# A change to a kernel

A Trainium2 kernel in raw Bass for eight cores. Each change is traced through the code before it is run; then its result is given, and at the end why.

## The inputs

From the reference program:

~~~python
D_MODEL = 2048
BATCH = 1
SEQ = 512
DEPTH = 1
N_MEM = 256
HEAD_DIM = 128
GDN_HEADS = 8
SB_HEADS = 4
MEM_HEADS = 4
GDN_WIDTH = GDN_HEADS * HEAD_DIM
SB_WIDTH = SB_HEADS * HEAD_DIM
MEM_WIDTH = MEM_HEADS * HEAD_DIM
MIX_WIDTH = GDN_WIDTH + SB_WIDTH + MEM_WIDTH
IN_COLS = 4 * GDN_WIDTH + 2 * GDN_HEADS + 3 * SB_WIDTH + MEM_WIDTH
CONV_WIDTH = 4
GDN_CHUNK = 64
SB_BLOCK = 128
PEER_HEADS = 8
PEER_N_KEYS = 128
PEER_N_EXPERTS = PEER_N_KEYS * PEER_N_KEYS
PEER_TOPK = 16
PEER_D_HALF = 128
PEER_D_QUERY = 2 * PEER_D_HALF
PEER_TOKEN_BLOCK = 128
DEEPNORM_ALPHA = (2 * DEPTH) ** 0.25
DEEPNORM_BETA = (8 * DEPTH) ** -0.25
LN_EPS = 1e-5
RMS_EPS = 1e-6
kernel_name = 'hybrid_gdn_stickbreak_mem_peer_deepnorm'
_drawn_inputs = setup_inputs
def setup_inputs(seed: int = 0) -> dict:
    key = jax.random.key(seed)
    ks = jax.random.split(key, 32)
    f32 = jnp.float32
    L = DEPTH
    def nrm(k, shape, scale):
        return jax.random.normal(k, shape, f32) * scale
    def gain(k, shape):
        return 1.0 + 0.02 * jax.random.normal(k, shape, f32)
    def bias(k, shape):
        return 0.02 * jax.random.normal(k, shape, f32)
    dt = jnp.exp(jax.random.uniform(ks[6], (L, GDN_HEADS), f32, math.log(1e-3), math.log(1e-1)))
    return {
        'x': nrm(ks[0], (BATCH, SEQ, D_MODEL), 1.0),
        'mem': nrm(ks[1], (BATCH, N_MEM, D_MODEL), 1.0),
        'ln_emb_w': gain(ks[2], (D_MODEL,)),
        'ln_emb_b': bias(ks[3], (D_MODEL,)),
        'w_in': nrm(ks[4], (L, D_MODEL, IN_COLS), D_MODEL ** -0.5),
        'conv_w': nrm(ks[5], (L, CONV_WIDTH, 3 * GDN_WIDTH), CONV_WIDTH ** -0.5),
        'a_log': jnp.log(jax.random.uniform(ks[7], (L, GDN_HEADS), f32, 1.0, 16.0)),
        'dt_bias': dt + jnp.log(-jnp.expm1(-dt)),
        'gdn_norm_w': gain(ks[8], (L, HEAD_DIM)),
        'sb_norm_w': gain(ks[9], (L, SB_WIDTH)),
        'mem_norm_w': gain(ks[10], (L, MEM_WIDTH)),
        'ln_mem_w': gain(ks[11], (L, D_MODEL)),
        'ln_mem_b': bias(ks[12], (L, D_MODEL)),
        'w_mem_kv': nrm(ks[13], (L, D_MODEL, 2 * MEM_WIDTH), D_MODEL ** -0.5),
        'w_out': nrm(ks[14], (L, MIX_WIDTH, D_MODEL), MIX_WIDTH ** -0.5 * DEEPNORM_BETA),
        'ln1_w': gain(ks[15], (L, D_MODEL)),
        'ln1_b': bias(ks[16], (L, D_MODEL)),
        'peer_wq': nrm(ks[17], (L, D_MODEL, PEER_HEADS * PEER_D_QUERY), D_MODEL ** -0.5),
        'peer_keys1': nrm(ks[18], (L, PEER_N_KEYS, PEER_D_HALF), PEER_D_HALF ** -0.5),
        'peer_keys2': nrm(ks[19], (L, PEER_N_KEYS, PEER_D_HALF), PEER_D_HALF ** -0.5),
        'peer_u': nrm(ks[20], (L, PEER_N_EXPERTS, D_MODEL), D_MODEL ** -0.5),
        'peer_v': nrm(ks[21], (L, PEER_N_EXPERTS, D_MODEL), DEEPNORM_BETA),
        'ln2_w': gain(ks[22], (L, D_MODEL)),
        'ln2_b': bias(ks[23], (L, D_MODEL)),
    }
def setup_inputs(seed=0):
    import zlib
    import numpy as np
    out = dict(_drawn_inputs(seed))
    spreads = {}
    factors = {'gdn_norm_w': 3.017,
     'sb_norm_w': 3.048,
     'mem_norm_w': 2.969,
     'ln2_w': 2.826,
     'ln2_b': 2.879}
    for name, (base, spread) in spreads.items():
        noise = np.random.default_rng([zlib.crc32(name.encode()), seed]).standard_normal(out[name].shape)
        drawn = base * np.exp(spread * noise) if base else spread * noise
        out[name] = __import__('jax').numpy.asarray(drawn.astype(out[name].dtype))
    for name, factor in factors.items():
        out[name] = (out[name] * factor).astype(out[name].dtype)
    return out
~~~

## The kernel

This version passes the check below. Parts that the changes do not touch are left out, as marked.

~~~python
from contextlib import ExitStack, contextmanager
import numpy as np
import concourse.bass as bass
from concourse import mybir
F32 = mybir.dt.float32
F32R = mybir.dt.float32r
U32 = mybir.dt.uint32
ALU = mybir.AluOpType
ACT = mybir.ActivationFunctionType
AX_X = mybir.AxisListType.X
CORES = 8
P = 128
T = 512
OWN = T // CORES
FIRST_OWN = T - OWN
TB = T // P
LAST = TB - 1
D = 2048
KD = D // P
M = 256
MB = M // P
GH, SH, MH = 8, 4, 4
HEADS = GH + SH + MH
TAPS = 4
PAD = TAPS - 1
LEVELS = 7
PH, KEYS, TOPK = 8, 128, 16
# ... lines 28 to 31 left out
UNIT = 2048
COLS = 512
DB = D // COLS
KQ = UNIT // COLS
# ... lines 36 to 46 left out
U_Q, U_K, U_V, U_Z = range(4)
UNITS_MEM, UNITS_ATT, UNITS_GDN, UNITS_OUT, UNITS_Q = 2 * MH, 4 * SH, 4 * GH, DB * HEADS // KQ, 2 * PH
EARLY_HEADS = [*range(GH, HEADS), *range(GH - 1)]
EARLY_BLOCKS = DB * len(EARLY_HEADS)
# ... lines 51 to 53 left out
ATT0 = UNITS_MEM
GDN0 = ATT0 + UNITS_ATT
OUT0 = GDN0 + UNITS_GDN
# ... lines 57 to 63 stand in the diff
SLOT += [RAW + n for n in range(LATE_RAW)]
# ... lines 65 to 75 stand in the diff
def over_columns(col):
# ... lines 77 to 81 left out
class Chain:
    def __init__(self, eng, sem):
        self.eng, self.sem, self.n = eng, sem, 0
# ... lines 85 to 87 left out
    def wait(self):
        self.eng.wait_ge(self.sem, self.n)
# ... lines 90 to 102 left out
class Core:
    def __init__(self, nc, ctx, dram):
# ... lines 105 to 117 left out
        self.raw = sb("w_raw", [P, RAW, UNIT])
        self.bank = ctx.enter_context(nc.psum_tensor("bank", [P, 8, 512], F32))
        self.s_loaded = [sem(f"w_loaded{r}") for r in range(RAW + LATE_RAW)]
        self.s_hi, self.s_lo, self.s_rest = sem("w_hi_done"), sem("w_lo_done"), sem("w_lo_rest_done")
        self.s_split_used, self.s_plain_used = sem("w_split_used"), sem("w_plain_used")
        self.s_ln1, self.s_out = sem("ln1_params_loaded"), sem("out_written")
    def open_activations(self, ctx):
        def sb(name, shape, dt=F32):
            return ctx.enter_context(self.nc.sbuf_tensor(name, shape, dt))
        self.act_hi, self.act_lo = sb("act_hi", [P, KD, T], F32R), sb("act_lo", [P, KD, T], F32R)
        self.act_own = sb("act_own", [P, KD, PAD + OWN])
        self.o_parts = sb("o_parts", [P, HEADS, 2, OWN], F32R)
        self.w_hi, self.w_lo = (sb(n, [P, 2, UNIT], F32R) for n in ("w_hi", "w_lo"))
    def open_memory(self, ctx):
        self.mk, self.mv = (ctx.enter_context(self.nc.sbuf_tensor(n, [P, MH, M], F32)) for n in ("mk", "mv"))
    def open_late_slots(self, ctx):
        self.late_raw = ctx.enter_context(self.nc.sbuf_tensor("late_raw", [P, LATE_RAW, UNIT], F32))
    def slot(self, c):
        n = SLOT[c]
        return self.raw[:, n, :] if n < RAW else self.late_raw[:, n - RAW, :]
    def ln1_params(self):
        return [self.slot(Q0 + 2 + i) for i in range(2)]
    def source(self, c):
# ... lines 141 to 144 left out
        if c < OUT0:
            return self.dram["w_gdn"][c - GDN0]
        if c < Q0:
            return self.dram["w_out"][c - OUT0]
        return self.dram["peer_wq"][c - Q0]
    def wait_slot(self, sp, c):
        before = EARLIER[c][-1:]
        if before and IS_SPLIT[before[0]]:
            self.wait_split(sp, before[0])
        elif before:
            sp.wait_ge(self.s_plain_used, ORDER[before[0]] + 1)
    def load_unit(self, sp, c):
        self.wait_slot(sp, c)
        sp.dma_start(self.slot(c), self.source(c)).then_inc(self.s_loaded[SLOT[c]], 16)
    def wait_loaded(self, eng, c):
# ... lines 160 to 166 stand in the diff
    def split_hi(self, act, c):
        n = ORDER[c]
        self.wait_loaded(act, c)
        if OUT0 < c < Q0:
            act.wait_ge(self.s_split_used, max(ORDER[OUT0], n + 1 - MIX_SLOTS))
        elif n >= 2:
            act.wait_ge(self.s_split_used, n - 1)
        act.activation(self.parts(c)[0], self.slot(c), ACT.Copy).then_inc(self.s_hi, 1)
    def split_lo(self, eng, c):
# ... lines 176 to 188 stand in the diff
        w_hi, w_lo = self.parts(c)
        for m in range(*part):
            k, term = divmod(m, 3)
            if m == 0:
                self.wait_split(pe, c)
            w = (w_lo if term == 2 else w_hi)[:, k * P:(k + 1) * P]
            x = (lo if term == 1 else hi)[:, k, :]
            mm = pe.matmul(out, w, x, start=(m == 0), stop=(m == SPLIT_MM - 1))
            if m == SPLIT_MM - 1:
                mm.then_inc(self.s_split_used, 1)
    def project_plain(self, pe, out, c, x, part=(0, PLAIN_MM)):
        for k in range(*part):
            if k == 0:
                self.wait_loaded(pe, c)
            mm = pe.matmul(out, self.slot(c)[:, k * P:(k + 1) * P], x[:, k, :], start=(k == 0), stop=(k == PLAIN_MM - 1))
            if k == PLAIN_MM - 1:
                mm.then_inc(self.s_plain_used, 1)
def constants(core):
    nc = core.nc
    with phase(nc) as ctx:
# ... lines 209 to 211 left out
        def _(pool):
# ... lines 213 to 218 left out
            pool.affine_select(out=core.ident[:, :], in_=core.ident[:, :], compare_op=ALU.not_equal, fill=1.0,
                               base=0, pattern=[[-1, P]], channel_multiplier=1).then_inc(cut, 1)
            pool.affine_select(out=core.tri_le[:, :], in_=core.tri_le[:, :], compare_op=ALU.is_ge, fill=0.0,
                               base=0, pattern=[[1, P]], channel_multiplier=-1).then_inc(cut, 1)
            pool.affine_select(out=core.tri_ge[:, :], in_=core.tri_ge[:, :], compare_op=ALU.is_ge, fill=0.0,
                               base=0, pattern=[[-1, P]], channel_multiplier=1).then_inc(cut, 1)
            for n, shift in enumerate((-OWN, 0, OWN)):
                if n:
                    pool.wait_ge(cut, 3 + n)
                pool.affine_select(out=core.both[:, :], in_=core.both[:, :], compare_op=ALU.not_equal, fill=1.0,
                                   base=shift, pattern=[[-1, P]], channel_multiplier=1).then_inc(cut, 1)
class LayerNorm:
# ... lines 231 to 233 left out
        self.core, self.slots = core, slots
# ... lines 235 to 240 left out
    def statistics(self, dve, chain, n, x):
        for q in range(DB):
            chain.mark(dve.bn_stats(self.stats[:, n % self.slots, q, :], x[:, q * COLS:(q + 1) * COLS]))
# ... lines 244 to 261 left out
    def center(self, dve, out, x, weight, rows=P):
        dve.scalar_tensor_tensor(out=out, in0=x, scalar=self.mean_var[0:rows, 0, 0:1], in1=weight,
                                 op0=ALU.subtract, op1=ALU.mult).then_inc(self.s_scaled, 1)
# ... lines 265 to 268 left out
    def weigh(self, eng, n, x, weight):
        eng.wait_ge(self.s_scaled, n + 1)
        eng.tensor_tensor(x, x, weight, ALU.mult).then_inc(self.s_weighed, 1)
    def add_bias(self, eng, n, x, bias, signal):
        eng.wait_ge(self.s_weighed, n + 1)
        eng.tensor_tensor(x, x, bias, ALU.add).then_inc(signal, 1)
def embed(core):
# ... lines 276 to 279 left out
    with phase(nc) as ctx:
# ... lines 281 to 284 left out
        mem_hi, mem_lo = sb("mem_hi", [P, KD, M], F32R), sb("mem_lo", [P, KD, M], F32R)
# ... lines 286 to 304 left out
        def _(sp):
# ... lines 306 to 327 left out
            for c in range(len(tiles), UNITS_MEM):
# ... lines 329 to 332 left out
            for c in range(UNITS_MEM, UNITS_MEM + RAW):
# ... lines 334 to 381 left out
        def slots(n, q):
            kind, b = tiles[n]
            hi, lo = (core.act_hi, core.act_lo) if kind == "x" else (mem_hi, mem_lo)
            return [a[:, 4 * q:4 * q + 4, b * P:(b + 1) * P] for a in (hi, lo)]
        @block.scalar
        def _(act):
# ... lines 388 to 397 left out
            def copy(c):
                act.wait_ge(core.s_split_used, ORDER[c] + 1)
# ... lines 400 to 415 left out
        def _(dve):
# ... lines 417 to 423 left out
            def low_parts(n):
                for q in range(4):
                    u = 4 * n + q
                    dve.wait_ge(s_t_hi, u + 1)
                    hi, lo = slots(n, q)
                    dve.tensor_tensor(lo, blocks(turned(n, q)), hi.bitcast(F32), ALU.subtract).then_inc(s_t_lo, 1)
            def center(n):
                dve.wait_ge(s_spread, 1)
                dve.scalar_tensor_tensor(out=row(n), in0=row(n), scalar=ln_mem.mean_var[:, n, 0:1], in1=mem_weight,
                                         op0=ALU.subtract, op1=ALU.mult).then_inc(s_centered, 1)
# ... lines 434 to 467 left out
def attention(core):
    nc, dram = core.nc, core.dram
    bank = core.bank
    with phase(nc) as ctx:
# ... lines 472 to 483 left out
        before, not_before = sb("before", [P, OWN]), sb("not_before", [P, OWN])
# ... lines 485 to 498 left out
        def unit(s, u):
            return ATT0 + 4 * s + u
# ... lines 501 to 607 left out
        def _(act):
            act.preload_act_table_set("natural_log_exp_and_others")
            def copied(c, dst, src, signal, scale=1.0):
                act.wait_ge(core.s_split_used if IS_SPLIT[c] else core.s_plain_used, ORDER[c] + 1)
# ... lines 612 to 621 left out
            for s in range(SH):
                copied(unit(s, U_SQ), sq[:, :], SQ_PS, s_sq, SCALE)
                if s:
                    take_turned(s - 1)
                copied(unit(s, U_MQ), mq[:, :], MQ_PS, s_mq, SCALE)
                copied(unit(s, U_SK), sk[:, :], SK_PS, s_sk)
# ... lines 628 to 637 left out
                core.split_hi(act, unit(s + 1, U_SK) if s + 1 < SH else GDN0 + U_K)
                act.wait_ge(s_arg_masked, s + 1)
                act.activation(z[:, :, :], z[:, :, :], ACT.Exp).then_inc(s_att, 1)
                copied(unit(s, U_SV), sv[:, :], SV_PS, s_sv)
                core.split_hi(act, unit(s + 1, U_SV) if s + 1 < SH else GDN0 + U_V)
            take_turned(SH - 1)
        @block.vector
        def _(dve):
# ... lines 646 to 658 left out
            def weigh(s):
                dve.wait_ge(s_turned, s + 1)
                for kind, head in ((MEM, GH + SH + s), (STICK, GH + s)):
                    hi, lo = core.o_parts[:, head, 0, :], core.o_parts[:, head, 1, :]
                    w = norm_w[:, 2 * s + kind:2 * s + kind + 1]
                    dve.tensor_scalar(hi, OT_PS[:, kind, :], w, None, ALU.mult).then_inc(s_ot, 1)
                    dve.wait_ge(s_ot, 4 * s + 2 * kind + 1)
                    dve.scalar_tensor_tensor(out=lo, in0=OT_PS[:, kind, :], scalar=w, in1=hi.bitcast(F32), op0=ALU.mult,
                                             op1=ALU.subtract).then_inc(s_ot, 1)
            dve.wait_ge(s_g_split, 1)
            dve.tensor_tensor(wg_parts[:, :, 1, :], wg[:, :, :], wg_parts[:, :, 0, :].bitcast(F32), ALU.subtract).then_inc(s_g_split, 1)
            dve.wait_ge(s_params, 16)
            for s in range(SH):
# ... lines 672 to 688 left out
                dve.tensor_tensor(z[:, :, :], z[:, :, :], AFTER_PS, ALU.subtract).then_inc(s_arg, 1)
# ... lines 690 to 692 left out
        def _(pool):
# ... lines 694 to 696 left out
            core.split_lo(pool, unit(0, U_SK))
            pool.tensor_tensor(before[:, :], core.tri_le[:, P - OWN:P], core.ident[:, P - OWN:P], ALU.subtract).then_inc(s_const, 1)
# ... lines 699 to 701 left out
            core.split_lo(pool, unit(0, U_SV))
            for s in range(SH):
# ... lines 704 to 707 left out
                core.split_lo(pool, unit(s + 1, U_SK) if s + 1 < SH else GDN0 + U_K)
                pool.wait_ge(s_arg, s + 1)
                pool.tensor_tensor(z[:, LAST, :], z[:, LAST, :], not_before[:, :], ALU.add).then_inc(s_arg_masked, 1)
                core.split_lo(pool, unit(s + 1, U_SV) if s + 1 < SH else GDN0 + U_V)
            power(SH - 1)
def delta_net(core):
    nc, dram = core.nc, core.dram
    bank = core.bank
    Q, K, V, Z = U_Q, U_K, U_V, U_Z
    with phase(nc) as ctx:
# ... lines 718 to 721 left out
        TOP = LEVELS - 1
        level_mask = sb("level_mask", [P, TOP, P])
# ... lines 724 to 727 left out
        pre_q, pre_z, pre_kv = sb("pre_q", [P, PAD + OWN]), sb("pre_z", [P, OWN]), sb("pre_kv", [P, 2, PAD + T])
        y_q, y_z, y_kv = sb("y_q", [P, OWN]), sb("y_z", [P, OWN]), sb("y_kv", [P, 2, T])
        th, sq_q, sq_k = sb("th", [P, T]), sb("squares_q", [P, OWN]), sb("squares_k", [P, T])
        beta_row = blocks(sq_k[:, :])
        log_run = sb("log_run", [P, T])
        decay, decay_le, exp_run = sb("decay", [P, T]), sb("decay_le", [P, OWN]), sb("exp_run", [P, OWN])
# ... lines 734 to 737 left out
        low_t, qk_t, q_run = sb("low_t", [P, T]), sb("qk_t", [P, OWN]), sb("q_run", [P, OWN])
        inv, inv_t = sb("inv", [P, T]), sb("inv_t", [P, T])
        k_beta, k_end, v_beta = sb("k_beta", [P, T]), sb("k_end", [P, T]), sb("v_beta", [P, T])
        w_t, v_new, state = sb("w_t", [P, T]), sb("v_new", [P, T]), sb("state", [P, P])
# ... lines 742 to 765 left out
        block = ctx.enter_context(nc.Block())
# ... lines 767 to 773 stand in the diff
            return gate_cols[:, :, k, :].rearrange("p h b -> p b h")
# ... lines 775 to 781 left out
        in_own = slice(FIRST_OWN, T)
        PRE = {Q: pre_q[:, :], K: pre_kv[:, 0, :], V: pre_kv[:, 1, :], Z: pre_z[:, :]}
        Y = {Q: y_q[:, :], K: y_k, V: y_v, Z: y_z[:, :]}
        WIDE = {Q: OWN, K: T, V: T, Z: OWN}
        PROJ_PS = {Q: bank[:, 0, 0:PAD + OWN], K: bank[:, 1, :], V: bank[:, 0, :], Z: bank[:, 1, 0:OWN]}
        COPY_TO = {Q: pre_q[:, :], K: pre_kv[:, 0, PAD:PAD + T], V: pre_kv[:, 1, PAD:PAD + T], Z: pre_z[:, :]}
        QK_PS, O_PS, OT_PS = bank[:, 4, 0:OWN], bank[0:OWN, 4, P:2 * P], bank[:, 4, 2 * P:2 * P + OWN]
        def load_runs(eng, h):
            rows = dram["run_rows"].rearrange("(b h) p -> h b p", h=GH)[h]
            eng.dma_start(log_run[:, :].rearrange("p (b n) -> p b n", b=TB), rows.partition_broadcast(P)).then_inc(s_log_run, 16)
        @block.sync
        def _(sp):
# ... lines 794 to 802 left out
            for c in range(GDN0 + RAW, Q0 + 2):
                core.load_unit(sp, c)
            for i, (tile, name) in enumerate(zip(core.ln1_params(), ("ln1_w", "ln1_b"))):
                core.wait_slot(sp, Q0 + 2 + i)
                sp.dma_start(tile, dram[name].partition_broadcast(P)).then_inc(core.s_ln1, 16)
            for c in range(Q0 + 4, Q0 + RAW - 1):
                core.load_unit(sp, c)
        @block.tensor
        def _(pe):
# ... lines 812 to 814 left out
            def turn_keys(h):
                pe.wait_ge(s_y[K], h + 1)
# ... lines 817 to 824 left out
            def project(h, u, part=None):
                if part is None or part[0] == 0:
                    before = {Q: (V, h), K: (Z, h), V: (Q, h + 1), Z: (K, h + 1)}[u]
                    if before[1]:
                        pe.wait_ge(s_copied[before[0]], before[1])
                if u in (K, V):
                    core.project_split(pe, PROJ_PS[u], unit(h, u), core.act_hi, core.act_lo, part or (0, SPLIT_MM))
                else:
                    x = core.act_own[:, :, :] if u == Q else core.act_own[:, :, PAD:PAD + OWN]
                    core.project_plain(pe, PROJ_PS[u], unit(h, u), x, part or (0, PLAIN_MM))
            def interleaved(wide, narrow):
                order = []
                for m in range(SPLIT_MM):
                    order.append((wide, m))
                    n, odd = divmod(m - PLAIN_START, 2)
                    if not odd and 0 <= n < PLAIN_MM:
# ... lines 841 to 850 stand in the diff
                    else:
# ... lines 852 to 864 stand in the diff
                pe.wait_ge(s_partial, d + 1)
                pe.matmul(bank[:, OUT_BANK[d], :], core.both[:, :], core.h1[:, d * COLS:(d + 1) * COLS], start=True, stop=False)
            stream = [(h, u, m) for h in range(1, GH) for u, m in interleaved(K, Q) + interleaved(V, Z)]
            done = [0]
            def fill(n):
                for i in range(done[0], done[0] + n):
                    if i < len(stream):
                        h, u, m = stream[i]
                        project(h, u, (m, m + 1))
                    else:
                        mix(i - len(stream))
                done[0] += n
            def turn_outputs(h):
                pe.wait_ge(s_on, h + 1)
# ... lines 879 to 885 stand in the diff
                    mm = pe.matmul(chunk(bank[:, 5, :], n), chunk(y_k, n), chunk(y_k, n), start=True, stop=True)
# ... lines 887 to 889 left out
                mm.then_inc(s_turned_v, 1)
# ... lines 891 to 901 stand in the diff
                                mm = pe.matmul(chunk(bank[:, 2, :], n), chunk(low_t, n), chunk(inv, n), start=True, stop=True)
# ... lines 903 to 909 stand in the diff
                                mm = pe.matmul(chunk(bank[:, 5, :], n), chunk(prod, n), chunk(inv_t, n), start=True, stop=True)
                            else:
# ... lines 912 to 918 stand in the diff
                                mm = pe.transpose(chunk(bank[:, 3, :], n), chunk(inv_t, n), core.ident[:, :])
                            else:
                                mm = pe.transpose(quarter(bank[:, 3, :], n, 0), quarter(inv_t, n, 0), core.ident[0:P // 2, 0:P // 2])
# ... lines 922 to 928 stand in the diff
                    mm = pe.matmul(chunk(bank[:, 6, :], n), chunk(k_beta, n), chunk(inv_t, n), start=True, stop=True)
                mm.then_inc(s_w_mm, 1)
                for n in range(TB):
# ... lines 932 to 938 left out
                        mm = pe.matmul(chunk(bank[:, 7, :], n), chunk(w_t, n), state[:, :], start=False, stop=True)
# ... lines 940 to 959 stand in the diff
                for part in range(2):
# ... lines 961 to 963 left out
            project(0, K, (SPLIT_MM // 4, SPLIT_MM))
# ... lines 965 to 969 left out
            project(0, V)
# ... lines 971 to 973 left out
            broadcast_betas(0)
# ... lines 975 to 981 stand in the diff
            fold(DB - 1)
        @block.scalar
        def _(act):
            def take(h, u):
                c = unit(h, u)
                act.wait_ge(core.s_split_used if IS_SPLIT[c] else core.s_plain_used, ORDER[c] + 1)
# ... lines 988 to 991 left out
            def tanh_z(h):
                act.wait_ge(s_y[V], h + 1)
# ... lines 994 to 1016 left out
                act.activation(w_t[:, :], bank[:, 6, :], ACT.Copy, scale=-1.0).then_inc(s_w, 1)
# ... lines 1018 to 1024 stand in the diff
                take(h + 1, Q)
                take(h + 1, K)
                core.split_hi(act, later(h, K))
                tanh(h + 1, Q)
                tanh(h + 1, K)
                take(h + 1, Z)
                take(h + 1, V)
                core.split_hi(act, later(h, V))
                exp_of_runs(h + 1)
                take_w(h)
# ... lines 1035 to 1040 stand in the diff
            act.wait_ge(s_g_in, 32)
            act.activation(a_log[:, :], a_log[:, :], ACT.Exp).then_inc(s_g_act, 1)
# ... lines 1043 to 1055 left out
            take(0, K)
            core.split_hi(act, unit(1, K))
            tanh(0, K)
            square(0)
            take(0, V)
            core.split_hi(act, unit(1, V))
            exp_of_runs(0)
            exp_of_decays(0)
            tanh(0, V)
# ... lines 1065 to 1068 left out
        def _(dve):
            chain = Chain(dve, s_chain)
            def conv(h, x, some):
                if some[0] == 0:
                    dve.wait_ge(s_copied[x], h + 1)
                for tap in some:
# ... lines 1075 to 1089 left out
            def decays(h):
                dve.wait_ge(s_log_run, 16 * (h + 1))
                dve.wait_ge(s_exp_run, h + 1)
                chain.link(dve.tensor_tensor(blocks(decay[:, :]), blocks(log_run[:, :]), over_columns(column(G_RUN, h)), ALU.subtract))
# ... lines 1094 to 1120 left out
            def apply_gate(h):
# ... lines 1122 to 1125 left out
                else:
                    hi, lo = core.o_parts[:, h, 0, :], core.o_parts[:, h, 1, :]
                    chain.link(dve.scalar_tensor_tensor(out=y_z[:, :], in0=OT_PS, scalar=norm_w[:, 0:1], in1=y_z[:, :],
# ... lines 1129 to 1138 stand in the diff
                dve.wait_ge(s_beta_b, h + 1)
                dve.tensor_tensor(low_t[:, :], low_t[:, :], bank[:, 3, :], ALU.mult).then_inc(s_low, 1)
                for lv in range(LEVELS):
                    if lv == 0:
# ... lines 1143 to 1151 stand in the diff
                        dve.tensor_tensor(blocks(k_beta[:, :]), blocks(bank[:, 6, :]), over_columns(now[:, C_BETA_EXP, :]), ALU.mult).then_inc(s_taken, 1)
                    else:
                        dve.wait_ge(s_prod_mm, (LEVELS - 1) * h + lv)
                        if lv < TOP:
                            dve.tensor_tensor(blocks(prod[:, :]), blocks(bank[:, 2, :]), over_blocks(level_mask[:, lv, :]), ALU.mult).then_inc(s_prod, 1)
# ... lines 1157 to 1170 stand in the diff
                        dve.wait_ge(s_x_mm, (LEVELS - 1) * h + lv + 1)
                        dve.tensor_copy(quarters(inv, 0), quarters(bank[:, 3, :], 0)).then_inc(s_x, 1)
                    elif lv + 1 < TOP:
                        dve.wait_ge(s_x_mm, (LEVELS - 1) * h + lv + 1)
# ... lines 1175 to 1182 stand in the diff
                        dve.tensor_tensor(blocks(v_beta[:, :]), blocks(bank[:, 7, :]), over_columns(column(G_BETA_HALF, h)), ALU.mult).then_inc(s_taken, 1)
# ... lines 1184 to 1186 left out
                    if lv == 2:
# ... lines 1188 to 1190 left out
                        if more:
                            dve.wait_ge(s_q_run, h + 1)
                            conv(h + 1, Q, range(TAPS))
                    if more and lv == 3:
                        silu(h + 1, Q)
                    if more and lv == 4:
                        conv(h + 1, K, (0, 1))
                    if more and lv == 5:
# ... lines 1199 to 1204 stand in the diff
                    if n < LAST:
# ... lines 1206 to 1212 left out
                    if more and n == 0:
                        conv(h + 1, V, (0, 1))
                    if more and n == 1:
                        conv(h + 1, V, (2, 3))
                        norms(h + 1)
                    if more and n == 2:
                        decays(h + 1)
                    if not more and n == 0:
                        add_partial(2)
                if more:
                    columns(h + 1)
                    silu(h + 1, V)
# ... lines 1225 to 1233 stand in the diff
                if d < DB - 1:
                    dve.wait_ge(s_mixed, d + 1)
                else:
                    dve.wait_ge(core.s_split_used, ORDER[OUT0 + EARLY_BLOCKS // KQ - 1] + 1)
                x = core.h1[:, d * COLS:(d + 1) * COLS]
                dve.scalar_tensor_tensor(out=x, in0=x, scalar=ALPHA, in1=bank[:, d % 2, :], op0=ALU.mult, op1=ALU.add).then_inc(s_partial, 1)
# ... lines 1240 to 1268 left out
            link(dve.tensor_tensor(gabs[:, :, :], gtotal[:, :, :], gx[:, :, :], ALU.subtract))
# ... lines 1270 to 1276 left out
            dve.wait_ge(s_cut, 2 * TOP - 1)
            chain.link(dve.tensor_scalar(norm_w[:, :], norm_w[:, :], 0.5, None, ALU.mult))
# ... lines 1279 to 1285 stand in the diff
            columns(0)
            silu(0, V)
# ... lines 1288 to 1292 left out
        def _(pool):
# ... lines 1294 to 1302 left out
            def turn(h):
# ... lines 1304 to 1307 left out
                if h:
# ... lines 1309 to 1324 stand in the diff
            pool.affine_select(out=odd, in_=odd, compare_op=ALU.not_equal, fill=1.0, base=0,
                               pattern=[[-2, P // 2], [0, 1]], channel_multiplier=1).then_inc(s_cut, 1)
            for lv in range(1, TOP):
                s = 1 << lv
                n = P // (2 * s)
                low = level_mask[:, lv, :].rearrange("p (n s) -> p n s", s=2 * s)[:, :, 0:s]
                pool.memset(low, 1.0).then_inc(s_fill, 1)
                pool.wait_ge(s_fill, lv + 1)
                pool.affine_select(out=low, in_=low, compare_op=ALU.is_ge, fill=0.0, base=-s,
                                   pattern=[[-2 * s, n], [0, s]], channel_multiplier=1).then_inc(s_cut, 1)
# ... lines 1335 to 1343 stand in the diff
            power(GH - 1)
def project_queries(core, pe, h1_t, h, some):
    for k in some:
        i, j = divmod(k, KD // 2)
        c = Q0 + 2 * h + i
        if j == 0:
            core.wait_loaded(pe, c)
        mm = pe.matmul(core.bank[:, QUERY_BANK, 0:2 * P], h1_t[:, k, :], core.slot(c)[:, j * 2 * P:(j + 1) * 2 * P],
                       start=(k == 0), stop=(k == KD - 1))
        if j == KD // 2 - 1:
            mm.then_inc(core.s_plain_used, 1)
def mix_out(core, h1_t, keys, s_keys):
    nc, dram, h1 = core.nc, core.dram, core.h1
    bank = core.bank
    with phase(nc) as ctx:
# ... lines 1359 to 1367 left out
        QUARTER_KD = KD // DB
        last_unit = Q0 - 1
        def cols(tile, d):
            return tile[:, d * COLS:(d + 1) * COLS]
        @block.sync
        def _(sp):
            sp.dma_start(keys[:, :, :], dram["peer_keys"].rearrange("p (s k) -> p s k", s=2)).then_inc(s_keys, 16)
            for c in range(Q0 + RAW, Q0 + RAW + LATE_RAW):
                core.load_unit(sp, c)
            core.load_unit(sp, Q0 + RAW - 1)
            sp.wait_ge(s_normed, DB)
            for c in range(Q0 + 2, Q0 + 4):
                core.load_unit(sp, c)
        @block.tensor
        def _(pe):
            core.wait_loaded(pe, last_unit)
            for d in range(DB):
                mm = pe.matmul(bank[:, OUT_BANK[d], :], core.o_last[:, :, :].rearrange("p a n -> p (a n)"),
                               cols(core.slot(last_unit), d), start=False, stop=True)
                mm.then_inc(s_mixed if d < DB - 1 else core.s_plain_used, 1)
# ... lines 1388 to 1397 left out
            project_queries(core, pe, h1_t, 0, range(KD - QUARTER_KD, KD))
# ... lines 1399 to 1405 left out
        def _(dve):
            chain = Chain(dve, s_chain)
            for d in range(DB):
                if d < DB - 1:
                    dve.wait_ge(s_mixed, d + 1)
                else:
                    dve.wait_ge(core.s_plain_used, ORDER[last_unit] + 1)
# ... lines 1413 to 1416 left out
            for some in (range(DB // 2), range(DB // 2, DB)):
                for d in some:
                    ln.center(dve, cols(h1, d), bank[:, OUT_BANK[d], :], cols(ln_w, d))
                dve.wait_ge(ln.s_rstd, 1)
                for d in some:
                    ln.finish(dve, d, cols(h1, d), cols(ln_b, d), s_normed)
# ... lines 1423 to 1425 left out
def experts(core, h1_t, keys, s_keys):
    nc, dram, h1 = core.nc, core.dram, core.h1
    bank = core.bank
    U_SLOTS, V_SLOTS, V_LATE, LAG, GROUP = 5, 5, 4, 5, 4
    C = TOPK * TOPK
    with phase(nc) as ctx:
# ... lines 1432 to 1439 left out
        top, pos = sb("top", [P, 1, TOPK]), sb("pos", [P, 1, TOPK], U32)
# ... lines 1441 to 1456 left out
        def cols(tile, d):
            return tile[:, d * COLS:(d + 1) * COLS]
        out_rows = v_rows[0:OWN, 0, :]
        @block.sync
        def _(sp):
            for c in range(Q0 + RAW + LATE_RAW, UNITS):
                core.load_unit(sp, c)
            sp.wait_ge(core.s_plain_used, ORDER[UNITS - 1] + 1)
            for tile, name in ((ln_w, "ln2_w"), (ln_b, "ln2_b")):
                sp.dma_start(tile, dram[name].partition_broadcast(OWN)).then_inc(s_params, 16)
            for d in range(DB):
                sp.wait_ge(s_normed, d + 1)
                sp.dma_start(dram["out"][:, d * COLS:(d + 1) * COLS], cols(out_rows, d)).then_inc(core.s_out, 16)
            sp.wait_ge(core.s_out, 16 * DB)
        @block.tensor
        def _(pe):
            for h in range(PH):
                if h:
                    pe.wait_ge(s_q, h)
                    project_queries(core, pe, h1_t, h, range(KD))
# ... lines 1477 to 1488 left out
            for d in range(DB):
                pe.wait_ge(s_acc, STEPS + 1 + d)
                pe.matmul(bank[0:OWN, 4 + d, :], core.both[:, 0:OWN], cols(acc, d), start=True, stop=True).then_inc(s_folded, 1)
        @block.scalar
        def _(act):
            def queries(h):
                act.wait_ge(core.s_plain_used, ORDER[Q0 + 2 * h + 1] + 1)
# ... lines 1496 to 1526 left out
        def _(dve):
# ... lines 1528 to 1544 left out
            def route(h):
# ... lines 1546 to 1554 left out
                dve.tensor_tensor(gate[:, :], top[:, 0, :], top[:, 0, 0:1].to_broadcast([P, TOPK]), ALU.subtract).then_inc(s_shifted, 1)
# ... lines 1556 to 1641 left out
        core = Core(nc, ctx, dram)
# ... lines 1643 to 1694 left out
    for core in range(CORES):
# ... lines 1696 to 1709 left out
~~~

## The check

Each version is built for the chip and then run in the instruction-level simulator with its race detector on. The run must end, and the outputs must be finite and agree with the reference within bounds. A version can fail by a data race, a semaphore race, a deadlock, NaN or inf, wrong values, a read of memory that it has not written, or a refusal by the build. The simulator fills memory that was never written with NaN and refuses most reads of bytes that still belong to an earlier tile.

## Change 1, to the kernel above

~~~diff
--- before.py
+++ after.py
@@ -57,7 +57,8 @@
 Q0 = OUT0 + UNITS_OUT
 IS_SPLIT = [True] * UNITS_MEM + [u in (U_SK, U_SV) for _ in range(SH) for u in range(4)]
 IS_SPLIT += [u in (U_K, U_V) for _ in range(GH) for u in range(4)]
-IS_SPLIT += [True] * (UNITS_OUT - 1) + [False] * (1 + UNITS_Q)
+PLAIN_MIX = (1, 2)
+IS_SPLIT += [i not in PLAIN_MIX for i in range(UNITS_OUT - 1)] + [False] * (1 + UNITS_Q)
 UNITS = len(IS_SPLIT)
 ORDER = [sum(x == IS_SPLIT[c] for x in IS_SPLIT[:c]) for c in range(UNITS)]
 SLOT = [c % (EARLY if c < UNITS_MEM else RAW) for c in range(Q0 + RAW)]
@@ -65,11 +66,14 @@
 SLOT += [SLOT[c - RAW - LATE_RAW] for c in range(len(SLOT), UNITS)]
 EARLIER = [[b for b in range(c) if SLOT[b] == SLOT[c]] for c in range(UNITS)]
 SPLIT_MM, PLAIN_MM = 3 * KD, KD
-MIX_MM, MIX_SLOTS = 2 * EARLY_BLOCKS, KD * T // UNIT
+MIX_SLOTS = KD * T // UNIT
+MIX = [(b, term) for b in range(EARLY_BLOCKS) for term in (range(2) if IS_SPLIT[OUT0 + b // KQ] else (None,))]
+PIECES = 4
+PIECE = UNIT // PIECES
 AHEAD = 31
-FILLS = [(6, 5, 5, 4, 3, 4, 2)] * (GH - 2) + [(5, 5, 5, 3, 1, 0, 1), (6, 5, 4, 3, 2, 2, 2)]
-SHARED_MEM, SHARED_OUT, SHARE = range(2, UNITS_MEM), range(OUT0 + 2, Q0 - 1), 1408
-SHARED = [*SHARED_MEM, *SHARED_OUT]
+FILLS = [[6] + [5] * 16 + [5] * 2 + [4] + [3, 4, 3, 4, 3, 4, 3] + [2, 2]] * (GH - 2)
+FILLS += [[6] + [5] * 16 + [5] * 2 + [2] + [1] * 7 + [1, 0], [3] + [2] * 2 + [4, 5] * 7 + [4] * 2 + [4] + [3] * 7 + [0]]
+SHARED, SHARE = range(2, UNITS_MEM), 1408
 PLAIN_START = 6
 def over_blocks(tile):
     return tile.unsqueeze(1).to_broadcast([P, TB, tile.shape[-1]])
@@ -160,7 +164,7 @@
         eng.wait_ge(self.s_loaded[SLOT[c]], 16 * (len(EARLIER[c]) + 1))
     def parts(self, c):
         if OUT0 < c < Q0:
-            j = (c - OUT0 - 1) % MIX_SLOTS
+            j = (ORDER[c] - ORDER[OUT0] - 1) % MIX_SLOTS
             flat = (a[:, :, :].rearrange("p k t -> p (k t)") for a in (self.act_hi, self.act_lo))
             return [a[:, j * UNIT:(j + 1) * UNIT] for a in flat]
         return self.w_hi[:, ORDER[c] % 2, :], self.w_lo[:, ORDER[c] % 2, :]
@@ -176,13 +180,19 @@
         hi, lo = self.parts(c)
         eng.wait_ge(self.s_hi, ORDER[c] + 1)
         cols = slice(0, SHARE if c in SHARED else UNIT)
+        eng.tensor_tensor(lo[:, cols], self.slot(c)[:, cols], hi[:, cols].bitcast(F32), ALU.subtract).then_inc(self.s_lo, PIECES)
+    def split_piece(self, eng, c, i):
+        hi, lo = self.parts(c)
+        cols = slice(i * PIECE, (i + 1) * PIECE)
+        if i == 0:
+            eng.wait_ge(self.s_hi, ORDER[c] + 1)
         eng.tensor_tensor(lo[:, cols], self.slot(c)[:, cols], hi[:, cols].bitcast(F32), ALU.subtract).then_inc(self.s_lo, 1)
     def split_rest(self, eng, c):
         hi, lo = self.parts(c)
         eng.wait_ge(self.s_hi, ORDER[c] + 1)
         eng.tensor_tensor(lo[:, SHARE:], self.slot(c)[:, SHARE:], hi[:, SHARE:].bitcast(F32), ALU.subtract).then_inc(self.s_rest, 1)
     def wait_split(self, eng, c):
-        eng.wait_ge(self.s_lo, ORDER[c] + 1)
+        eng.wait_ge(self.s_lo, PIECES * (ORDER[c] + 1))
         if c in SHARED:
             eng.wait_ge(self.s_rest, SHARED.index(c) + 1)
     def project_split(self, pe, out, c, hi, lo, part=(0, SPLIT_MM)):
@@ -767,7 +777,9 @@
         def unit(h, u):
             return GDN0 + 4 * h + u
         def later(h, u):
-            return unit(h + 2, u) if h + 2 < GH else OUT0 + (K, V).index(u)
+            return unit(h + 2, u) if h + 2 < GH else MIX_SPLIT[(K, V).index(u)]
+        MIX_SPLIT = [c for c in range(OUT0, Q0 - 1) if IS_SPLIT[c]]
+        EARLY_HI = 4
         def chunk(tile, n):
             return tile[:, n * P:(n + 1) * P]
         def kind(k):
@@ -841,10 +853,10 @@
                         order.append((narrow, n))
                 return order
             def mix(n):
-                b, term = divmod(n, 2)
+                b, term = MIX[n]
                 d, i = divmod(b, len(EARLY_HEADS))
                 c, place = OUT0 + b // KQ, b % KQ
-                first, last = i == 0 and term == 0, i == len(EARLY_HEADS) - 1 and term == 1
+                first, last = i == 0 and not term, i == len(EARLY_HEADS) - 1 and term != 0
                 if first:
                     if d < 2:
                         pe.wait_ge(s_copied[(V, Z)[d]], GH)
@@ -852,13 +864,15 @@
                         pe.wait_ge(s_partial, d - 1)
                 if place == 0 and term == 0:
                     core.wait_split(pe, c)
-                if EARLY_HEADS[i] == GH - 2 and n < 2 * len(EARLY_HEADS):
+                elif place == 0 and term is None:
+                    core.wait_loaded(pe, c)
+                if EARLY_HEADS[i] == GH - 2 and d == 0:
                     pe.wait_ge(s_ot, GH - 1)
-                w = core.parts(c)[term][:, place * COLS:(place + 1) * COLS]
-                mm = pe.matmul(bank[:, d % 2, :], core.o_parts[:, EARLY_HEADS[i], :, :].rearrange("p a n -> p (a n)"), w,
-                               start=first, stop=last)
-                if place == KQ - 1 and term == 1:
-                    mm.then_inc(core.s_split_used, 1)
+                o = core.o_parts[:, EARLY_HEADS[i], :, :].rearrange("p a n -> p (a n)")
+                w = (core.slot(c) if term is None else core.parts(c)[term])[:, place * COLS:(place + 1) * COLS]
+                mm = pe.matmul(bank[:, d % 2, :], o.bitcast(F32) if term is None else o, w, start=first, stop=last)
+                if place == KQ - 1 and term != 0:
+                    mm.then_inc(core.s_plain_used if term is None else core.s_split_used, 1)
                 elif last:
                     mm.then_inc(s_mixed, 1)
             def fold(d):
@@ -879,7 +893,7 @@
                 pe.transpose(OT_PS, o[:, :], core.ident[0:OWN, 0:OWN]).then_inc(s_o_turned, 1)
             def turn(h):
                 more = h + 1 < GH
-                first, level, top, inverse, values, states, end = FILLS[h]
+                places = iter(FILLS[h])
                 for x in (Q, K, V):
                     pe.wait_ge(s_y[x], h + 1)
                 for n in range(TB):
@@ -891,11 +905,10 @@
                 if h:
                     pe.wait_ge(s_o, h)
                 pe.matmul(QK_PS, chunk(y_k, LAST), y_q[:, :], start=True, stop=True).then_inc(s_qk, 1)
-                fill(first)
+                fill(next(places))
                 for lv in range(LEVELS):
-                    some = level if lv < TOP else top
                     if lv:
-                        fill(some)
+                        fill(next(places))
                         pe.wait_ge(s_x, (LEVELS - 1) * h + lv)
                         for n in range(TB):
                             if lv < TOP:
@@ -903,7 +916,7 @@
                             else:
                                 mm = pe.matmul(quarter(bank[:, 2, :], n, 0), quarter(low_t, n, 1), quarter(inv, n, 0), start=True, stop=True)
                         mm.then_inc(s_prod_mm, 1)
-                        fill(some)
+                        fill(next(places))
                         pe.wait_ge(s_prod, (LEVELS - 1) * h + lv)
                         for n in range(TB):
                             if lv < TOP:
@@ -912,7 +925,7 @@
                                 mm = pe.matmul(quarter(bank[:, 5, :], n, 1), quarter(prod, n, 0), quarter(inv, n, 1), start=True, stop=True)
                         mm.then_inc(s_xt_mm, 1)
                     if lv < TOP:
-                        fill(level)
+                        fill(next(places))
                         pe.wait_ge(s_xt, LEVELS * h + lv + 1)
                         for n in range(TB):
                             if lv + 1 < TOP:
@@ -922,7 +935,7 @@
                         mm.then_inc(s_x_mm, 1)
                     if lv == 0 and h:
                         turn_outputs(h - 1)
-                fill(inverse)
+                fill(next(places))
                 pe.wait_ge(s_xt, LEVELS * (h + 1))
                 pe.wait_ge(s_taken, 4 * (h + 1))
                 for n in range(TB):
@@ -940,20 +953,21 @@
                     mm.then_inc(s_v_mm, 1)
                     if n == LAST:
                         pe.matmul(O_PS, q_run[:, :], state[:, :], start=True, stop=False)
-                    fill(values)
+                    fill(next(places))
                     pe.wait_ge(s_v, TB * h + n + 1)
                     if n < LAST:
                         pe.matmul(bank[:, 5, 0:P], chunk(k_end, n), chunk(v_new, n), start=True, stop=True).then_inc(s_s_mm, 1)
-                        fill(states)
+                        fill(next(places))
                     else:
                         pe.matmul(O_PS, qk_t[:, :], chunk(v_new, n), start=False, stop=True).then_inc(s_o_mm, 1)
                     if n == 1 and more:
                         turn_keys(h + 1)
                         square_sums(h + 1)
-                fill(end)
+                fill(next(places))
                 if more:
                     broadcast_betas(h + 1)
-                    fill(end)
+                    fill(next(places))
+                assert not [*places], h
             project(0, K, (0, SPLIT_MM // 4))
             pe.wait_ge(s_g_copied, 1)
             for b in range(TB):
@@ -975,7 +989,7 @@
             fill(AHEAD)
             for h in range(GH):
                 turn(h)
-            assert done[0] == len(stream) + MIX_MM, done
+            assert done[0] == len(stream) + len(MIX), done
             for d in range(DB - 1):
                 fold(d)
             turn_outputs(GH - 1)
@@ -1018,7 +1032,7 @@
             def turn(h):
                 tanh_z(h)
                 if h + 1 == GH:
-                    for c in range(OUT0 + 2, Q0 - 1):
+                    for c in MIX_SPLIT[EARLY_HI:]:
                         core.split_hi(act, c)
                     take_w(h)
                     return
@@ -1035,6 +1049,9 @@
                 square(h + 1)
                 exp_of_decays(h + 1)
                 tanh(h + 1, V)
+                if h + 2 == GH:
+                    for c in MIX_SPLIT[2:EARLY_HI]:
+                        core.split_hi(act, c)
             act.activation(ab_t, bank[0:4 * GH, GATES_BANK, :], ACT.Copy).then_inc(s_g_copied, 1)
             act.preload_act_table_set("natural_log_exp_and_others")
             take(0, Q)
@@ -1129,10 +1146,17 @@
                                                         op0=ALU.mult, op1=ALU.mult))
                     chain.link(dve.tensor_copy(hi, y_z[:, :]))
                     dve.tensor_tensor(lo, y_z[:, :], hi.bitcast(F32), ALU.subtract).then_inc(s_ot, 1)
+            lowered = [0]
+            split_units = [unit(h, u) for h in range(1, GH) for u in (K, V)] + MIX_SPLIT
+            def lower(n):
+                for i in range(lowered[0], lowered[0] + n):
+                    core.split_piece(dve, split_units[i // PIECES], i % PIECES)
+                lowered[0] += n
             def turn(h):
                 more = h + 1 < GH
                 chain.mark(dve.tensor_copy(now[:, :, :], col[:, :, :]))
                 chain.mark(dve.tensor_copy(q_scale_now[:, :], q_scale[:, :]))
+                lower(2 if more else 3)
                 dve.wait_ge(s_kk, h + 1)
                 dve.wait_ge(s_decay, h + 1)
                 chain.link(dve.tensor_tensor(low_t[:, :], bank[:, 5, :], decay[:, :], ALU.mult))
@@ -1143,9 +1167,7 @@
                         dve.wait_ge(s_low, h + 1)
                         chain.link(dve.tensor_tensor(blocks(inv_t[:, :]), blocks(low_t[:, :]), over_blocks(level_mask[:, 0, :]), ALU.mult))
                         dve.tensor_tensor(blocks(inv_t[:, :]), blocks(inv_t[:, :]), over_blocks(core.ident[:, :]), ALU.add).then_inc(s_xt, 1)
-                        if not more:
-                            split_rest(0)
-                            split_rest(1)
+                        lower(1 if more else 3)
                         if h:
                             norm(h - 1)
                         dve.wait_ge(s_turned_k, h + 1)
@@ -1157,14 +1179,18 @@
                         else:
                             dve.tensor_copy(quarters(prod, 0), quarters(bank[:, 2, :], 0)).then_inc(s_prod, 1)
                         if not more:
-                            split_rest(2 * lv + 1)
+                            lower(2 if lv < TOP else 3)
+                        elif lv in (1, 3, 4, 5):
+                            lower(1)
                         dve.wait_ge(s_xt_mm, (LEVELS - 1) * h + lv)
                         if lv < TOP:
                             dve.tensor_tensor(inv_t[:, :], inv_t[:, :], bank[:, 5, :], ALU.add).then_inc(s_xt, 1)
                         else:
                             dve.tensor_copy(quarters(inv_t, 1), quarters(bank[:, 5, :], 1)).then_inc(s_xt, 1)
                     if not more:
-                        split_rest(2 * lv + 2)
+                        lower(2 if 0 < lv < TOP else 3)
+                    elif lv == 3:
+                        lower(1)
                     if lv + 1 == TOP:
                         dve.wait_ge(s_xt, LEVELS * h + lv + 1)
                         dve.tensor_copy(quarters(inv, 1), inv_t[P // 2:P, :].rearrange("p (b a n) -> p b a n", b=TB, a=2)[:, :, 1, :])
@@ -1175,8 +1201,10 @@
                         dve.tensor_copy(inv[:, :], bank[:, 3, :]).then_inc(s_x, 1)
                     if lv == 0 and h:
                         apply_gate(h - 1)
-                    if not more and lv in (2, 4):
-                        add_partial(lv // 2 - 1)
+                    if not more and 0 < lv < TOP:
+                        lower(2)
+                    if not more and lv in (1, 4):
+                        add_partial(lv // 4)
                     if lv == 1:
                         dve.tensor_tensor(blocks(k_end[:, :]), blocks(bank[:, 6, :]), over_columns(now[:, C_TO_END, :]), ALU.mult).then_inc(s_taken, 1)
                         dve.wait_ge(s_turned_v, h + 1)
@@ -1199,6 +1227,8 @@
                         conv(h + 1, K, (2, 3))
                 if more:
                     silu(h + 1, K)
+                else:
+                    lower(PIECES * len(split_units) - lowered[0])
                 for n in range(TB):
                     dve.wait_ge(s_v_mm, TB * h + n + 1)
                     dve.tensor_copy(chunk(v_new, n), chunk(bank[:, 7, :], n)).then_inc(s_v, 1)
@@ -1225,9 +1255,6 @@
                 measure(h)
                 if not more:
                     add_partial(DB - 1)
-            def split_rest(i):
-                if i < len(SHARED_OUT):
-                    core.split_rest(dve, SHARED_OUT[i])
             def add_partial(d):
                 if d == 0:
                     dve.wait_ge(s_rows, 16)
@@ -1279,7 +1306,9 @@
             conv(0, Q, range(TAPS))
             silu(0, Q)
             conv(0, K, range(TAPS))
+            lower(2)
             silu(0, K)
+            lower(2)
             decays(0)
             norms(0)
             conv(0, V, range(TAPS))
@@ -1309,16 +1338,8 @@
                     pool.wait_ge(s_o_mm, h)
                 pool.tensor_tensor(q_run[:, :], y_q[:, :], exp_run[:, :], ALU.mult).then_inc(s_q_run, 1)
                 if h + 1 < GH:
-                    core.split_lo(pool, later(h, K))
-                    if h + 2 == GH:
-                        core.split_lo(pool, later(h, V))
                     inv_norms(h + 1)
-                    if h + 2 < GH:
-                        core.split_lo(pool, later(h, V))
                     masked_decay(h + 1)
-                else:
-                    for c in range(OUT0 + 2, Q0 - 1):
-                        core.split_lo(pool, c)
             pool.memset(level_mask[:, :, :], 0.0).then_inc(s_fill, 1)
             pool.wait_ge(s_fill, 1)
             odd = level_mask[:, 0, :].rearrange("p (n s) -> p n s", s=2)[:, :, 1:2]
@@ -1335,9 +1356,7 @@
                 pool.wait_ge(s_cut, 2 * lv)
                 pool.affine_select(out=low, in_=low, compare_op=ALU.is_ge, fill=0.0, base=2 * s - 1,
                                    pattern=[[2 * s, n], [0, s]], channel_multiplier=-1).then_inc(s_cut, 1)
-            core.split_lo(pool, unit(1, K))
             inv_norms(0)
-            core.split_lo(pool, unit(1, V))
             masked_decay(0)
             for h in range(GH):
                 turn(h)
~~~

### Trace

**Step 1, the hunks.**
- Constants: `PLAIN_MIX = (1, 2)` makes units OUT0+1 and OUT0+2 plain. `MIX`, `PIECES`, `PIECE` and per-place `FILLS` are new. `SHARED` keeps only memory units.
- `parts`: j comes from `ORDER`.
- `split_lo` raises `s_lo` by 4, `split_piece` by 1, and `wait_split` waits for 4(ORDER+1).
- `later`, `MIX_SPLIT`, `EARLY_HI`: order of the high parts.
- `mix`: term None reads the raw slot as fp32 and raises `s_plain_used`.
- PE `turn`: one fill amount per place.
- ACT: two high parts move into turn 6.
- DVE: `lower` takes all low parts of delta_net. `add_partial(0)` moves to level 1, `add_partial(1)` stays at level 4.
- Pool: its `split_lo` calls in delta_net go.

**Step 2, counts.** UNITS_OUT = 4·16/4 = 16. EARLY_BLOCKS = 4·15 = 60, so units OUT0..OUT0+14. Units 1 and 2 hold blocks 4..11, so `MIX` has 120−8 = 112 items. The stream has 7·128 = 896.

Places per turn: 1 first, 1 + 5·3 + 2 = 18 in the levels, 1 inverse, 7 in the chunk loop, 2 at the end (1 in turn 7): 29, or 28. The lists have 1+16+2+1+7+2 = 29, again 29, and 1+2+14+2+1+7+1 = 28. Sums: 128 for h = 0..5, 106 for h = 6, 103 for h = 7. 31+768+106+103 = 1008 = 896+112. `assert not [*places], h` and the `done` assertion hold.

**Step 3, slots of the split parts.** ORDER[OUT0] = 8+8+16 = 32. OUT0 uses `w_hi` slot 0; OUT0+3 is n = 33, j = 0; OUT0+4 is j = 1; n = 36 is j = 3; n = 37 is j = 0 again. Can n = 33 overwrite `act_hi` while V of head 7 reads it? `max(ORDER[OUT0], n + 1 - MIX_SLOTS)` is 32, reached only after all 32 projections. For n = 37 it is 34, so n = 33 is used up. DVE's low part follows `s_hi`, which carries that order. Safe.

**Step 4, `s_lo` with two producers.** Pool raises it by 4 per unit in embed and attention: 16 memory/attention units plus GDN0+U_K and GDN0+U_V give 18·4 = 72. DVE raises it only in delta_net, after the attention block. A wait for 4(n+1) is met only when all pieces through unit n are done, since `split_units` is in ORDER order. The last value is 45·4 = 180. `phase` is left out, so its closing barrier is not visible. Even so, before piece 0 DVE waits for `s_cut`, which Pool raises in delta_net, after its last `split_lo` of attention. An increment of 4 on a compute instruction is a new form: the Trainium skill's key constraints say compute semaphores increment by 1, and state no refusal of another amount by the builder. This leaves a residual risk.

**Step 5, DVE pieces in ordinary turns.** Pieces 0..3 (unit(1,K)) come before turn 0: n = 18, whose high part waits for 17 uses, which is K(0). Each turn with `more` lowers 2+1+4+1 = 8. Turn 0: unit(1,V) at the start through level 1, unit(2,K) over levels 3..5. In turn h PE meets V(h+1) at item 64 of the head: 31+6+5·6 = 67, the sixth level fill, between prod and xt of level 2. DVE has finished the V pieces in level 1, before its `s_xt`. K(h+2)'s pieces start in level 3 and need K(h+1) used, which happened in that same fill. PE first needs them at the inverse fill (97 items), after level 5. No circle.

**Step 6, turn 6.** PE enters with 799 items; after 96 it has 895. `fill(2)` at the inverse place runs the last stream item and mix(0). That waits for `s_copied[V]` 8: ACT's `take(7,V)` comes before `take_w`, and its earlier `tanh(7,K)` needs DVE conv work at levels 4 and 5, which needs nothing from PE beyond level 6. OUT0's pieces 56..59 are done at levels 3..5. mix(8) is block 4, plain, and waits with `core.wait_loaded(pe, c)`. It closes.

**Step 7, turn 7 as a three-engine walk.** Mix items issued by PE: 12 first, 14 after level 0, 16/20/25 in level 1, 29/34/38, 43/47/52, 56/61/65, 70/74/79, 83/87, 91, then 112. Pieces lowered by DVE: 63, 66, 69, then 71/73/75, 77/79/81, 83/85/87, 89/91/93, 95/97/99, 102/105, 108.

Unit n = 33+k occupies items 16+8k..23+8k and needs 64+4k pieces; the high part of n = 37+k needs 24+8k items.
- Item 16 (64 pieces) in level 1: DVE has 69 from level 0.
- Item 24 (68): 69.
- Item 64 (88) falls in the last fill of level 4: DVE reaches 89 before it waits for `s_xt_mm`.
- Item 88 (100) in the inverse fill: DVE has 102.
- Item 104 (108): DVE runs the remainder before it waits for `s_v_mm`.

In reverse, piece 76 in level 2 needs 24 items (29 issued). Piece 80 after the x copy of level 2 needs 32 (38). Piece 100 needs 72 (83). Piece 104 needs 80 (87). No cycle appears.

**Step 8, folded sums.** Column block 0 ends at item 21, within the 25 issued in level 1, so `add_partial(0)` there is served; item 20's `s_ot` of 7 comes from `apply_gate(6)` at level 0. Block 1 ends at item 51, within 52 before level 4. Item 52 waits for `s_partial` 1, item 82 for 2, both earlier on DVE. Blocks 14, 29, 44 raise `s_mixed`; block 59 closes a unit and raises `s_split_used`, for which d = 3 waits.

**Step 9, the plain operand.** Both operands are fp32: `o.bitcast(F32)` and the raw slot, 128 by 512 into one bank. `start=first` is false for blocks 4..11, so they add to the group. The raw value carries hi plus lo, so the sum is the same. `not term` and `term != 0` treat None as both first-capable and last. `s_plain_used` rises at blocks 7 and 11, after every Q and Z and before the last unit, as `ORDER` counts. Slot reuse waits on that in `wait_slot`. RAW is left out, but the loader waits only for items 11 and 15, both early in turn 7.

**Step 10, removed waits.** Pool loses waits on `s_hi`. Could `inv_norms` or `masked_decay` have been ordered only through them? Their bodies are left out; the waits visible around them neither show nor exclude it. `split_rest` on DVE goes together with `SHARED_OUT`, and `wait_split` asks `s_rest` only for memory units. The new DVE instructions write `w_lo` and `act_lo`, not read by their neighbours, with inputs from partition 0.

**Step 11, weighing.** No printed line gives a fault. The riskiest new access is the early write of OUT0+3..5 over `act_hi` in turn 6, closed by `max(ORDER[OUT0], n + 1 - MIX_SLOTS)`. What remains is an unseen Pool ordering and the increment by 4. The forecast is a pass.

Verdict before the run: it passes the check (chance of passing: 80 in 100).

### Result

The version passed the check. It also gave the right result on a Trainium2 chip.

## Why change 1 passed

A near version deadlocked:

~~~text
DeadlockException: Deadlock detected!
simulate(): machine quiescent with 11 timeline(s) still parked — deadlock:
  Core 0: ACT waits for PE, PE waits for ACT.
  Core 0: ACT is stuck at I-4911 (Activation, kernel.py:1002): w_split_used (Sem114) is 31 and must be >= 32. PE I-4311 (Matmult, kernel.py:206) would add 1, but comes 3 instructions after I-4308, where PE is stuck; 13 more instructions would add to it.
  Core 0: PE is stuck at I-4308 (EventSemaphore, just before kernel.py:950): delta_w_ready (Sem174) is 6 and must be >= 7. ACT I-4919 (Activation, kernel.py:1031) would add 1, but comes 5 instructions after I-4911, where ACT is stuck; 1 more instruction would add to it.
[cut]
~~~

From that version to this one:

~~~diff
--- before.py
+++ after.py
@@ -73,5 +73,5 @@
 AHEAD = 31
 FILLS = [[6] + [5] * 16 + [5] * 2 + [4] + [3, 4, 3, 4, 3, 4, 3] + [2, 2]] * (GH - 2)
-FILLS += [[6] + [5] * 16 + [3] * 2 + [1] + [2, 1, 2, 1, 2, 1, 2] + [1, 1], [3] + [2] * 2 + [4, 5] * 7 + [4] * 2 + [4] + [3] * 7 + [0]]
+FILLS += [[6] + [5] * 16 + [5] * 2 + [2] + [1] * 7 + [1, 0], [3] + [2] * 2 + [4, 5] * 7 + [4] * 2 + [4] + [3] * 7 + [0]]
 SHARED, SHARE = range(2, UNITS_MEM), 1408
 PLAIN_START = 6
~~~

The tightest place is turn 6. On ACT, `take(h + 1, V)` comes before `take_w(h)`; the first needs the last product of V of head 7 (ORDER 31, so 32 uses), the second raises the count PE waits for in the chunk loop. PE must therefore issue all 896 stream items before that wait. This rule comes from the order of the printed ACT lines and from the wait that the message names.

In this version PE enters turn 6 with 31 + 6·128 = 799 items. The first 19 amounts give 6 + 80 + 10 = 96, so 895, and the inverse place's 2 give 897. `[6] + [5] * 16 + [5] * 2 + [2]` keeps it right.

The near version differs only in that list: 6 + 80 + 6 gives 891, the inverse 1 gives 892. Its message shows ACT at `w_split_used` 31 of 32 and PE at `delta_w_ready` 6 of 7, each waiting for the other. The 13 further increments match the 13 split mix units, so the missing one is V of head 7. The wait itself stands in left-out lines of the chunk loop. It is met at the second chunk, after amounts 2 and 1: 895, one product short. At the first chunk, with 892 issued, the missing product would be at least four instructions away, and the message says 3. Both lists sum to 106, so the final assertion cannot tell them apart.

The trace in hindsight. Step 6 decided it: 895 items before the inverse place, then `fill(2)` finishes the stream, with `take(7,V)` ahead of `take_w`. It tied this to the copy that mix(0) awaits, and did not name PE's own wait for ACT's `take_w`, the one the near version stuck on.

Two doubts stayed open. Step 4's increment of 4 meets a skill page that says compute semaphores go by 1; this version was accepted and gave the right result in the simulator and on the chip, so a strict reading of that line disagrees with the result. Step 10 rested on left-out Pool bodies; the race detector found nothing there. Step 4's phase barrier is also unseen.

To carry over. When filler matmuls are redistributed between the places of a turn, check the running total at each cross-engine wait, not only the sum: the product another engine needs before it can raise that wait must already be issued.
